# A change to a kernel

A Trainium2 kernel in raw Bass for eight cores. Each change is traced through the code before it is run; then its result is given, and at the end why.

## The inputs

From the reference program:

~~~python
D_MODEL = 1024
BATCH = 16
SEQ = 2048
DEPTH = 1
RET_HEADS = 4
RET_DK = 256
RET_DV = 512
RET_QK_W = RET_HEADS * RET_DK
RET_V_W = RET_HEADS * RET_DV
RET_CHUNK = 128
ROPE_BASE = 10000.0
POOL_WINDOWS = (2, 4, 8, 16)
POOL_GROUPS = 4
POOL_GROUP_W = 256
POOL_W = POOL_GROUPS * POOL_GROUP_W
IN_SIZES = (RET_QK_W, RET_QK_W, RET_V_W, RET_V_W, POOL_W, D_MODEL, D_MODEL)
IN_W = sum(IN_SIZES)
D_FF = 2816
N_MOD = 9
EPS = 1e-6
def setup_inputs(seed: int = 0) -> dict:
    key = jax.random.key(seed)
    ks = jax.random.split(key, 20)
    f = jnp.float32
    def nrm(k, shape, s):
        return jax.random.normal(k, shape, f) * s
    L, D = DEPTH, D_MODEL
    return {
        "x": nrm(ks[0], (BATCH, SEQ, D), 1.0),
        "c": nrm(ks[1], (BATCH, D), 1.0),
        "ada_w": nrm(ks[2], (L, D, N_MOD * D), 0.5 * D ** -0.5),
        "ada_b": nrm(ks[3], (L, N_MOD * D), 0.01),
        "norm_ffn1": 1.0 + nrm(ks[4], (L, D), 0.02),
        "ffn1_w13": nrm(ks[5], (L, D, 2 * D_FF), D ** -0.5),
        "ffn1_w2": nrm(ks[6], (L, D_FF, D), D_FF ** -0.5),
        "norm_mix": 1.0 + nrm(ks[7], (L, D), 0.02),
        "w_in": nrm(ks[8], (L, D, IN_W), D ** -0.5),
        "ret_gn_w": 1.0 + nrm(ks[9], (L, RET_V_W), 0.02),
        "w_ret_branch": nrm(ks[10], (L, RET_V_W, D), RET_V_W ** -0.5),
        "pool_lin": nrm(ks[11], (L, POOL_GROUPS, POOL_GROUP_W, POOL_GROUP_W), POOL_GROUP_W ** -0.5),
        "pool_scale": 1.0 + nrm(ks[12], (L, POOL_W), 0.1),
        "w_pool_branch": nrm(ks[13], (L, POOL_W, D), POOL_W ** -0.5),
        "w_out": nrm(ks[14], (L, D, D), D ** -0.5),
        "norm_ffn2": 1.0 + nrm(ks[15], (L, D), 0.02),
        "ffn2_w13": nrm(ks[16], (L, D, 2 * D_FF), D ** -0.5),
        "ffn2_w2": nrm(ks[17], (L, D_FF, D), D_FF ** -0.5),
        "norm_final": 1.0 + nrm(ks[18], (D,), 0.02),
    }
~~~

## The kernel

This version passes the check below. Parts that the changes do not touch are left out, as marked.

~~~python
import numpy as np
from contextlib import ExitStack
import concourse.bass as bass
import concourse.mybir as mybir
from concourse.bass_utils import run_bass_kernel_spmd
F32 = mybir.dt.float32
BF16 = mybir.dt.bfloat16
U8 = mybir.dt.uint8
AF = mybir.ActivationFunctionType
ALU = mybir.AluOpType
NCORES = 8
D = 1024
SEQ = 2048
BPC = 2
T = 512
NT = SEQ // T
NTILES = BPC * NT
# ... lines 18 to 24 left out
def _consts():
    half = 128
    inv = (1.0 / (10000.0 ** (np.arange(half, dtype=np.float32) / half))).astype(np.float32)
# ... lines 28 to 31 left out
    cs = np.stack([cosT.reshape(128, NT, T), sinT.reshape(128, NT, T)], axis=0).transpose(2, 1, 0, 3)
# ... lines 33 to 46 left out
    cst = np.concatenate([ident, mask.reshape(128, 512), kdec, epst, rcfix.reshape(128, 64)], axis=1).astype(np.float32)
    cdec = [float(np.exp(lg[h] * 128.0)) for h in range(4)]
    return np.ascontiguousarray(cs), cst, cdec
C_ID, C_MASK, C_KDEC, C_EPS, C_RC, C_END = 0, 128, 640, 644, 648, 712
V_GN, V_PS, V_FIN = 104, 120, 96
class Fill:
    def __init__(self, seq, bank, use):
        self.seq, self.bank, self.use = seq, bank, use
        self.full = seq + 1
        self.free = use + 1
class Banks:
# ... lines 58 to 62 left out
    def take(self, *key, bank=None):
# ... lines 64 to 66 left out
        elif bank == "high":
# ... lines 68 to 76 left out
def build_program():
    cs_np, cst_np, cdec = _consts()
    nc = bass.Bass("TRN2", target_bir_lowering=False)
    def din(name, shape, dt=F32):
        return nc.dram_tensor(name, list(shape), dt, kind="ExternalInput").ap()
# ... lines 82 to 85 left out
    w13_d = [din("ffn1_w13", [11, 4, 128, 1024]), din("ffn2_w13", [11, 4, 128, 1024])]
    w2_d = [din("ffn1_w2", [8, 4, 128, 704]), din("ffn2_w2", [8, 4, 128, 704])]
    win_d = din("w_in", [18, 4, 128, 1024])
    wr_d = din("w_ret", [8, 128, 16, 128])
    pl_d = din("pool_lin_t", [128, 4, 2, 256])
    wp_d = din("w_pool", [4, 128, 2, 1024])
    wo_d = din("w_out", [2, 4, 128, 1024])
    cs_d = din("cossin", [NT, 128, 2, T])
    cst_d = din("cst", [128, C_END])
    out_d = nc.dram_tensor("out", [NTILES, 128, 8, T], F32, kind="ExternalOutput").ap()
    def scr(name, shape):
        return nc.dram_tensor(name, list(shape), BF16, kind="Internal").ap()
    s13 = [scr("s13_0", [11, 128, 4096]), scr("s13_1", [11, 128, 4096])]
    s2 = [scr("s2_0", [8, 128, 2816]), scr("s2_1", [8, 128, 2816])]
    sin_s = scr("s_in", [18, 128, 4096])
    sr = scr("s_r", [8, 128, 16, 128])
    sp_s = scr("s_p", [2, 128, 4096])
    so_s = scr("s_o", [2, 128, 4096])
    xs_d = nc.dram_tensor("x_between", [NTILES, 128, 8, T], F32, kind="Internal").ap()
# ... lines 105 to 108 left out
    def sb(off, shape, dt):
# ... lines 110 to 114 left out
        elif len(shape) == 3:
            ap = ap.rearrange("p (a b c) -> p a b c", a=shape[0], b=shape[1])
        return ap
    def psf(f, c0=0, c1=512):
        return pst[f.bank][:, c0:c1]
    def psh(f, c0=0, c1=1024):
        return pst[f.bank][:, :].bitcast(BF16)[:, c0:c1]
    stF = sb(32768, (4, 2, 512), F32)
    stB = sb(49152, (4, 2, 512), BF16)
    hT = [sb(57344, (8, 512), BF16), sb(65536, (8, 512), BF16)]
    cosv = sb(73728, (512,), F32)
    sinv = sb(75776, (512,), F32)
    cossin = sb(73728, (2, 512), F32)
    cst = sb(77824, (C_END,), F32)
# ... lines 129 to 133 left out
    Asc = sb(M0 + 1664, (3, 2, 8), F32)
# ... lines 135 to 150 left out
    xT = [sb(0, (8, 512), F32), sb(16384, (8, 512), F32), sb(32768, (8, 512), F32), ar(16384, (8, 512), F32)]
# ... lines 152 to 163 left out
    plT = sb(73728, (4, 2, 256), BF16)
# ... lines 165 to 171 left out
    rsd = ar(57344, (512,), F32)
# ... lines 173 to 175 left out
    v_tok = ar(16384, (4, 2048), BF16)
    sgT = ar(32768, (16, 512), BF16)
    rtmp = [[ar(32768 + 8192 * j + 2048 * i, (512,), F32) for i in range(4)] for j in range(2)]
    kd = ar(49152, (4, 256), BF16)
    S_sb = [ar(51200, (512,), BF16), ar(52224, (512,), BF16)]
# ... lines 181 to 189 left out
    def sem(name):
        return es.enter_context(nc.semaphore(name))
    full = sem("psum_full")
    free = [sem(f"bank_free{i}") for i in range(8)]
# ... lines 194 to 196 left out
    s_mods = sem("mod_scales")
    s_ada = [sem(f"ada_buffer{i}") for i in range(6)]
    s_ad = sem("ada_product")
# ... lines 200 to 203 left out
    s_plT = sem("pool_lin_loaded")
# ... lines 205 to 209 left out
    for name, n in (("w13_0", 11), ("w2_0", 8), ("in", 18), ("o", 2), ("w13_1", 11), ("w2_1", 8)):
# ... lines 211 to 213 left out
    s_xs = [[sem(f"x{j}_half{i}_stored") for i in range(2)] for j in range(4)]
    s_cs = sem("cos_sin_loaded")
    s_out = sem("out_stored")
    s_sq = sem("squares")
    s_sum = sem("squares_added")
    s_rsd = sem("rms_reciprocal")
    s_xn = sem("x_normed")
    s_h = sem("h_written")
# ... lines 222 to 228 stand in the diff
    s_vq = sem("head_var_eps")
    s_sq4 = sem("head_std")
    s_rcp = sem("head_reciprocal")
    s_rs4 = sem("head_scale")
# ... lines 233 to 242 left out
    ps = Banks()
    stages = ([("J", p) for p in range(NTILES // 2)] + [("M", t) for t in range(NTILES)]
              + [("F", t) for t in range(NTILES)])
    def early_norm(kind, t):
        return (t - 1, 3) if kind == "F" and t else None
    def late_norms(kind, t):
        if kind == "J":
            return [(2 * t + 2, 0), (2 * t + 3, 0)] if t < 3 else [(0, 1)]
        if kind == "M":
# ... lines 252 to 262 left out
    def normed_at(j, dc):
        return xT[2 + j[0]][:, dc, :] if job[j] < 2 else tmpn[dc % 2]
    def up_order(p):
        first = [(0, 0), (1, 0), (0, 1), (1, 1)] if p == 0 else []
        return first + [(blk, j) for blk in range(len(first) // 2, 11) for j in range(2)]
# ... lines 268 to 283 left out
    for kind, t in stages:
        if kind in "JF":
            l = 0 if kind == "J" else 1
            for blk in range(11):
                loads.append(((t, f"w13_{l}", blk), rows(s13[l][blk], 8), (8, 512)))
            for ds in range(8):
                loads.append(((t, f"w2_{l}", ds), rows(s2[l][ds], NS), (NS, 128)))
        else:
            for blk in range(18):
                loads.append(((t, "in", blk), rows(sin_s[blk], 8), (8, 512)))
            for blk in range(4):
                loads.append(((t, "r", blk), sr[2 * blk:2 * blk + 2].rearrange("h p e c -> p h e c"), (2, 16, 128)))
            for blk in range(2):
                loads.append(((t, "p", blk), rows(sp_s[blk], 8), (8, 512)))
            for blk in range(2):
# ... lines 299 to 315 stand in the diff
    ada_before = [max([i for i in range(j) if ada_buffer[i] == ada_buffer[j]], default=None) for j in range(72)]
    ada_loads = {}
    for j in range(16, 72):
        ada_loads.setdefault(ada_block[ada_before[j]] + 5 if ada_before[j] >= 16 else 0, []).append(j)
    ada_use = [ada_buffer[:j].count(ada_buffer[j]) for j in range(72)]
    @block.tensor
    def _(e):
        def begin(*key, bank=None):
            f = ps.take(*key, bank=bank)
            if f.use:
                e.wait_ge(free[f.bank], f.use)
# ... lines 327 to 333 left out
        def evacuated(*key):
            f = ps[key]
            e.wait_ge(free[f.bank], f.free)
        def norm_sum(j):
            f = begin("norm", *j)
            if j in by_pe:
                for dc in range(8):
                    e.wait_ge(s_sq, 8 * job[j] + dc + 1)
                    i = e.matmul(psf(f), lhsT=onesb, rhs=sq[:, dc, :], start=dc == 0, stop=dc == 7)
            else:
                e.wait_ge(s_sum, 7 * nth_sum[j] + 7)
                i = e.matmul(psf(f), lhsT=onesb, rhs=sqsumb, start=True, stop=True)
            i.then_inc(full, 1)
        def up(t, l, blk, w, sl):
            s = 2 * blk + sl
            for half in range(2):
                f = begin("up", t, l, s, half)
                for dc in range(8):
                    if s == 0 and half == 0:
                        e.wait_ge(s_h, 8 * nth_norm[t, 2 * l] + dc + 1)
                    c0 = half * 256 + sl * 128
                    i = e.matmul(psf(f), lhsT=w[:, dc, c0:c0 + 128], rhs=hT[t % 2][:, dc, :], start=dc == 0, stop=dc == 7)
                i.then_inc(full, 1)
            return f
        def down(t, l, ds, w, hidden):
            f = begin("down", t, l, ds)
            for s in range(NS):
                if ds == 0:
                    evacuated("up", t, l, s, 1)
                i = e.matmul(psf(f), lhsT=w[:, s, :], rhs=hidden(s), start=s == 0, stop=s == NS - 1)
            i.then_inc(full, 1)
            return f
        def fold_pool(g):
            e.wait_ge(s_wps, 2 * g + 2)
            if g == 0:
                e.wait_ge(s_plT, 16)
            for cc in range(2):
                for n in range(2):
                    f = begin("fold", g, cc, n)
                    for jj in range(2):
                        i = e.matmul(psf(f), lhsT=plT[:, g, jj, cc * 128:(cc + 1) * 128],
                                     rhs=wpb[:, jj, n * 512:(n + 1) * 512], start=jj == 0, stop=jj == 1)
                    i.then_inc(full, 1)
        def ffn_pair(p):
            late = late_norms("J", p)
            for n, (blk, j) in enumerate(up_order(p)):
                w = weights(p, "w13_0", blk)
# ... lines 381 to 386 left out
                done_with(p, "w13_0", blk, f)
            for ds in range(8):
                w = weights(p, "w2_0", ds)
                for j in range(2):
# ... lines 391 to 397 stand in the diff
            early, late = early_norm("F", t), late_norms("F", t)
            for blk in range(11):
                w = weights(t, "w13_1", blk)
                for sl in range(2):
# ... lines 402 to 404 left out
                done_with(t, "w13_1", blk, f)
            for ds in range(8):
                w = weights(t, "w2_1", ds)
                f = down(t, 1, ds, w, lambda s: hid[:, s, :])
                done_with(t, "w2_1", ds, f)
                if ds == 0 and late:
                    norm_sum(late[0])
        def mixer(t):
            h = hT[t % 2]
            held = {}
            def project(name, i, blk0, bank=None):
# ... lines 416 to 419 left out
                for dc in range(8):
                    if name == "q" and i == 0:
                        e.wait_ge(s_h, 8 * nth_norm[t, 1] + dc + 1)
                    m = e.matmul(psf(f), lhsT=held[name][:, dc, i % 4 * 128:(i % 4 + 1) * 128], rhs=h[:, dc, :],
                                 start=dc == 0, stop=dc == 7)
                m.then_inc(full, 1)
# ... lines 426 to 431 stand in the diff
                for fc in range(8):
                    m = e.transpose(psh(f, fc * 128, (fc + 1) * 128), kT[:, fc, c * 128:(c + 1) * 128], identb)
                m.then_inc(full, 1)
            def scores(c, bank):
                f = begin("score", t, c, bank=bank)
                cs = slice(c * 128, (c + 1) * 128)
                for hd in range(4):
                    for fi in range(2):
                        fc = 2 * hd + fi
                        m = e.matmul(psf(f, hd * 128, (hd + 1) * 128), lhsT=kT[:, fc, cs], rhs=qT[:, fc, cs],
                                     start=fi == 0, stop=fi == 1)
                m.then_inc(full, 1)
            def heads_out(c):
                k = 4 * t + c
                for hd in range(4):
                    f = begin("o", t, c, hd, bank=hd)
                    if hd == 0:
# ... lines 449 to 464 stand in the diff
                    f = begin("st", t, c, hd, dc, bank="high")
                    e.matmul(psf(f), lhsT=kd[:, hd, dc * 128:(dc + 1) * 128],
                             rhs=v_tok[:, c, hd * 512:(hd + 1) * 512], start=True, stop=True).then_inc(full, 1)
            def heads_transposed(c, u, bank):
                f = begin("ot", t, c, u, bank=bank)
                for hd in (2 * u, 2 * u + 1):
                    evacuated("o", t, c, hd)
                    for e4 in range(4):
                        k = 4 * (hd - 2 * u) + e4
                        m = e.transpose(psh(f, k * 128, (k + 1) * 128), on_t[c % 2][:, hd, e4 * 128:(e4 + 1) * 128],
# ... lines 475 to 480 left out
            for nb in range(4):
                w = weights(t, "in", 4 + nb)
                for c in range(4):
                    f = begin("v", t, 4 * nb + c)
                    for dc in range(8):
                        m = e.matmul(psf(f), lhsT=h[:, dc, c * 128:(c + 1) * 128], rhs=w[:, dc, :],
# ... lines 487 to 489 left out
                if nb == 0:
                    norm_sum(late_norms("M", t)[0])
# ... lines 492 to 521 left out
            for blk in range(4):
                w = weights(t, "r", blk)
                for dl in range(2):
# ... lines 525 to 527 left out
                    for ec in range(16):
                        m = e.matmul(psf(f), lhsT=w[:, dl, ec, :], rhs=sgT[:, ec, :], start=ec == 0, stop=ec == 15)
                    m.then_inc(full, 1)
                done_with(t, "r", blk, f)
            for blk in range(2):
                w = weights(t, "p", blk)
                for dl in range(4):
                    f = begin("yp", t, 4 * blk + dl)
                    for kc in range(8):
                        if blk == 0 and dl == 0 and kc % 2 == 0:
                            if t % NT:
                                e.wait_ge(s_pd, 4 * t + kc // 2 + 1)
                            else:
                                e.wait_ge(s_pf, 4 * (t // NT) + kc // 2 + 1)
                        m = e.matmul(psf(f), lhsT=w[:, kc, dl * 128:(dl + 1) * 128], rhs=pooledT[:, kc, :],
# ... lines 543 to 545 left out
            for blk in range(2):
                w = weights(t, "o", blk)
                for dl in range(4):
                    f = begin("wo", t, 4 * blk + dl)
                    for kc in range(8):
                        if blk == 0 and dl == 0:
                            e.wait_ge(s_mg, 8 * t + kc + 1)
                        m = e.matmul(psf(f), lhsT=w[:, kc, dl * 128:(dl + 1) * 128], rhs=merged[:, kc, :],
# ... lines 554 to 558 left out
        for kind, t in stages:
            if kind == "J":
                ffn_pair(t)
            elif kind == "M":
# ... lines 563 to 567 left out
    def _(e):
        at = 0
        def ring_load():
# ... lines 571 to 574 left out
            if t == 0:
# ... lines 576 to 578 left out
                elif name == "p":
# ... lines 580 to 584 left out
        def ada_load(j):
            if ada_use[j]:
                e.wait_ge(s_ad, 2 * ada_before[j] + 2)
            e.dma_start(out=adab[ada_buffer[j]], in_=adaw_d[j]).then_inc(s_ada[ada_buffer[j]], 16)
        def wr_load(i):
            if i:
                e.wait_ge(s_wrs, i)
            else:
                e.wait_ge(s_ad, 2 * 72)
            e.dma_start(out=wrf, in_=wr_d[i]).then_inc(s_wrl, 16)
        def wr_store(i):
            e.wait_ge(s_wrs, i + 1)
            e.dma_start(out=sr[i], in_=wrb[i % 2]).then_inc(s_wrst[i % 2], 16)
        def wp_load(g):
            if g:
                e.wait_ge(s_wps, 2 * g)
            else:
                e.wait_ge(s_wrs, 8)
            e.dma_start(out=wpf, in_=wp_d[g]).then_inc(s_wpl, 16)
        def fold_store(g):
            for cc in range(2):
                kc = 2 * g + cc
                for n in range(2):
                    f = ps["fold", g, cc, n]
                    e.wait_ge(free[f.bank], f.free)
                e.dma_start(out=sp_s[:, :, kc * 512:(kc + 1) * 512].rearrange("b p c -> p b c"),
                            in_=wfold[:, cc, :].rearrange("p (b c) -> p b c", b=2)).then_inc(s_wfst, 16)
        def x_load(j, half):
            t, n = j
            b = xbuf(j)
            if n == 2 and t >= 2:
                e.wait_ge(s_fo, 8 * nth_final[t - 2, 3] + 4 * half + 4)
            elif x_use(j) > 1:
                e.wait_ge(s_xs[b][half], 16 * (x_use(j) - 1))
            if n:
                e.wait_ge(s_xs[xbuf((t, n - 1))][half], 16 * x_use((t, n - 1)))
            src = xs_d if n else x_d
            e.dma_start(out=xT[b][:, 4 * half:4 * half + 4, :], in_=src[t][:, 4 * half:4 * half + 4, :]).then_inc(
                s_x[b][half], 16)
        def x_store(j, half):
            t, n = j
            b = xbuf(j)
            f = ps["wo", t, 4 * half + 3] if n else ps["down", t, 0, 4 * half + 3]
            e.wait_ge(free[f.bank], f.free)
            e.dma_start(out=xs_d[t][:, 4 * half:4 * half + 4, :], in_=xT[b][:, 4 * half:4 * half + 4, :]).then_inc(
                s_xs[b][half], 16)
        def beside(k, n):
            kind, t = stages[k]
            before = stages[k - 1] if k else None
            if before and before[0] == "J" and n in (0, 4):
                for j in range(2):
                    x_store((2 * before[1] + j, 0), n // 4)
            if before and before[0] == "M" and n in (3, 4):
                x_store((before[1], 1), n - 3)
            if before and before[0] == "F":
# ... lines 640 to 642 left out
                if n in (10, 12):
                    for j in late_norms(kind, t):
                        x_load(j, (n - 10) // 2)
            elif n in (5, 6):
                for j in late_norms(kind, t):
                    x_load(j, n - 5)
            if kind == "J":
# ... lines 650 to 677 stand in the diff
        for k, (kind, t) in enumerate(stages):
            if kind == "M":
                if t:
                    e.wait_ge(s_rt, 8 * t)
                    e.wait_ge(s_ro, 16 * t)
                else:
                    f = ps["fold", 3, 1, 1]
                    e.wait_ge(full, f.full)
                e.dma_start(out=cossin, in_=cs_d[t % NT]).then_inc(s_cs, 16)
            for n in range(26 if kind == "M" else 19):
                if k or n >= 2:
                    ring_load()
                beside(k, n)
        for dc in range(8):
            store(NTILES - 1, dc)
        e.wait_ge(s_out, 16 * 8 * NTILES)
    @block.scalar
    def _(e):
        def square(j, dc):
# ... lines 697 to 701 left out
            e.activation(out=sq[:, dc, :] if j in by_pe else sqf[dc % 3], in_=xT[xbuf(j)][:, dc, :], func=AF.Square, bias=0.0,
                         scale=1.0).then_inc(s_sq, 1)
# ... lines 704 to 707 left out
        def root(j):
            f = ps[("norm",) + j]
            if job[j]:
# ... lines 711 to 713 left out
                else:
                    e.wait_ge(s_xn, 8 * nth_norm[before] + 8)
            e.wait_ge(full, f.full)
            e.activation(out=rsd, in_=psf(f), func=AF.Sqrt, bias=EPS, scale=1.0).then_inc(free[f.bank], 1)
# ... lines 718 to 723 stand in the diff
            f = ps["up", t, l, s, 0]
            e.wait_ge(full, f.full)
            if last:
                g = ps[last]
                e.wait_ge(free[g.bank], g.free)
            e.activation(out=dst, in_=psf(f), func=AF.Silu, bias=0.0, scale=1.0).then_inc(free[f.bank], 1)
        def folded(g):
# ... lines 731 to 734 left out
            for cc in range(2):
                for n in range(2):
                    f = ps["fold", g, cc, n]
                    e.wait_ge(full, f.full)
                    e.copy(out=wfold[:, cc, n * 512:(n + 1) * 512], in_=psf(f)).then_inc(free[f.bank], 1)
        def ffn_pair(p):
            late = late_norms("J", p)
            done = []
            for n, (blk, j) in enumerate(up_order(p)):
                for sl in range(2):
                    step, t, s = 2 * n + sl, 2 * p + j, 2 * blk + sl
                    silu(t, 0, s, sa2[step % 2], done[step - 2] if step >= 2 else None)
                    done.append(("up", t, 0, s, 1))
                    if p == 0 and step == 1:
                        root((1, 0))
                    if p == 0 and step in (2, 3):
                        for dc in range(4 * step - 8, 4 * step - 4):
                            affine((1, 0), dc)
                    if 20 <= step < 28:
                        square_next(late[0], step - 20)
                    if step == 33:
                        root(late[0])
                    if 34 <= step < 42 and len(late) > 1:
                        square_next(late[1], step - 34)
            if late[0][1] == 1:
                e.wait_ge(s_mods, 3)
            for q in range(16):
                f = ps["down", 2 * p + q % 2, 0, q // 2]
                e.wait_ge(full, f.full)
# ... lines 764 to 770 stand in the diff
                        root(late[1])
                    if 7 <= q < 11:
                        affine(late[1], 2 * q - 14)
                        affine(late[1], 2 * q - 13)
        def ffn(t):
# ... lines 776 to 782 left out
            for ds in range(8):
                if late and ds:
                    affine(late[0], ds - 1)
                if late and ds == 7:
                    affine(late[0], 7)
                f = ps["down", t, 1, ds]
                e.wait_ge(free[f.bank], f.free)
                square((t, 3), ds)
                if late and ds == 0:
                    root(late[0])
        def mixer(t):
            late = late_norms("M", t)[0]
            for dc in range(8):
                square_next(late, dc)
            if t == 0:
                for half in range(2):
                    e.wait_ge(s_xs[3][half], 16 * 2)
            for i in range(16):
# ... lines 801 to 803 left out
                e.copy(out=v_tok[:, c, nb * 512:(nb + 1) * 512], in_=psf(f)).then_inc(free[f.bank], 1)
                if i == 5:
                    root(late)
                if i >= 8:
                    if late == (0, 2) and i == 8:
                        e.wait_ge(s_mods, 5)
                    affine(late, i - 8)
            def gate(i):
                f = ps["g", t, i]
                e.wait_ge(full, f.full)
                e.activation(out=sgT[:, i, :], in_=psf(f), func=AF.Silu, bias=0.0, scale=1.0).then_inc(free[f.bank], 1)
            def pool_in(i):
# ... lines 816 to 820 left out
                e.copy(out=U[g % 2][:, i % 2, 16:528], in_=psf(f)).then_inc(free[f.bank], 1)
            def sigmoid(name, dst, i):
                f = ps[name, t, i]
                e.wait_ge(full, f.full)
                e.activation(out=dst[:, i, :], in_=psf(f), func=AF.Sigmoid, bias=0.0, scale=1.0).then_inc(
                    free[f.bank], 1)
            def fill(c, i):
                if c < 2:
                    gate(8 * c + i)
                elif 2 <= i < 6:
# ... lines 831 to 833 left out
            def head_norm(c, hd):
# ... lines 835 to 839 left out
                e.activation(out=on_t[c % 2][:, hd, :], in_=psf(f), func=AF.Identity, scale=rs4[:, hd:hd + 1],
                             bias=nb4[:, hd:hd + 1]).then_inc(free[f.bank], 1)
            for c in range(4):
# ... lines 843 to 845 left out
                e.activation(out=sq4, in_=vq4, func=AF.Sqrt, bias=0.0, scale=1.0).then_inc(s_sq4, 1)
# ... lines 847 to 857 left out
        e.activation(out=cb_flat, in_=cb_flat, func=AF.Silu, bias=0.0, scale=1.0).then_inc(s_cact, 1)
        for dc in range(8):
            square_next((0, 0), dc)
        root((0, 0))
        e.wait_ge(s_mods, 1)
        for dc in range(8):
            affine((0, 0), dc)
        for dc in range(8):
            square_next((1, 0), dc)
        for kind, t in stages:
            if kind == "J":
                ffn_pair(t)
            elif kind == "M":
# ... lines 871 to 875 left out
    def _(e):
# ... lines 877 to 885 left out
        def recip(j):
            f = ps[("norm",) + j]
            e.wait_ge(free[f.bank], f.free)
            e.reciprocal(out=rsd, in_=rsd).then_inc(s_rsd, 1)
        def final(j, dc):
            if dc == 0:
                e.wait_ge(s_rsd, job[j] + 1)
                if nth_final[j]:
                    e.wait_ge(s_out, 16 * 8 * nth_final[j])
            e.scalar_tensor_tensor(out=ofin[:, dc, :], in0=xT[xbuf(j)][:, dc, :], scalar=vecT[:, V_FIN + dc:V_FIN + dc + 1],
                                   in1=rsd, op0=ALU.mult, op1=ALU.mult).then_inc(s_fo, 1)
        def ada(j):
            buf = ada_buffer[j]
            e.wait_ge(s_ada[buf], 16 * (ada_use[j] + 1))
            for b in range(BPC):
                n = 2 * j + b
                if n >= 2:
                    e.wait_ge(s_ad, n - 1)
                e.scalar_tensor_tensor(out=junk[b], in0=adab[buf], scalar=1.0, in1=cb[:, b, :], op0=ALU.mult,
                                       op1=ALU.mult, accum_out=modR[:, b, j:j + 1]).then_inc(s_ad, 1)
# ... lines 906 to 908 left out
            e.wait_ge(s_ad, 2 * j + 2)
            e.tensor_tensor(out=modT[:, :, 8 * i:8 * i + 8], in0=modR[:, :, 8 * i:8 * i + 8],
                            in1=vecT[:, 8 * i:8 * i + 8].unsqueeze(1).broadcast_to([128, 2, 8]),
                            op=ALU.add).then_inc(s_ms, 1)
            e.wait_ge(s_ms, i + 1)
            if i % 3 == 1:
                e.scalar_tensor_tensor(out=Asc[:, n, :, :], in0=modT[:, :, 8 * i:8 * i + 8], scalar=1.0,
                                       in1=vecT[:, 72 + 8 * n:80 + 8 * n].unsqueeze(1).broadcast_to([128, 2, 8]),
                                       op0=ALU.add, op1=ALU.mult).then_inc(s_mods, 1)
            elif i % 3 == 2:
                e.tensor_scalar(out=Gsc[:, n, :, :], in0=modT[:, :, 8 * i:8 * i + 8],
                                scalar1=0.5 if n != 1 else 1.0, scalar2=None, op0=ALU.mult).then_inc(s_mods, 1)
        def scale_w_ret(i):
# ... lines 922 to 924 left out
            e.tensor_tensor(out=wrb[i % 2], in0=wrf, in1=vecT[:, V_GN:V_GN + 16].unsqueeze(2).broadcast_to([128, 16, 128]),
                            op=ALU.mult).then_inc(s_wrs, 1)
        def scale_w_pool(g):
            e.wait_ge(s_wpl, 16 * (g + 1))
            if g:
                f = ps["fold", g - 1, 1, 1]
                e.wait_ge(full, f.full)
            else:
                e.wait_ge(s_wrst[0], 16 * 4)
            for jj in range(2):
                e.tensor_scalar(out=wpb[:, jj, :], in0=wpf[:, jj, :],
                                scalar1=vecT[:, V_PS + 2 * g + jj:V_PS + 2 * g + jj + 1],
                                scalar2=None, op0=ALU.mult).then_inc(s_wps, 1)
        def product(t, l, s, silu, dst):
            f, g = ps["up", t, l, s, 0], ps["up", t, l, s, 1]
            e.wait_ge(free[f.bank], f.free)
            e.wait_ge(full, g.full)
            e.tensor_tensor(out=dst, in0=silu, in1=psf(g), op=ALU.mult).then_inc(free[g.bank], 1)
        def residual(t, l, ds):
            x = xT[xbuf((t, 2 * l))]
            f = ps["down", t, l, ds]
            e.wait_ge(full, f.full)
            e.scalar_tensor_tensor(out=x[:, ds, :], in0=psf(f), scalar=Gsc[:, 2 * l, t // NT, ds:ds + 1], in1=x[:, ds, :],
                                   op0=ALU.mult, op1=ALU.add).then_inc(free[f.bank], 1)
        def ffn_pair(p):
            late = late_norms("J", p)
            def between(step):
                if ada_at(p, step) is not None:
# ... lines 953 to 960 stand in the diff
                    product(2 * p + j, 0, s, sa2[step % 2], hid2[j][s])
                    if p == 0 and step == 1:
                        recip((1, 0))
                    if 20 <= step < 28:
                        add_square(late[0], step - 20)
                    if step == 34:
                        recip(late[0])
                    if 34 <= step < 42 and len(late) > 1:
                        add_square(late[1], step - 34)
                    between(step)
            if p == 0:
                e.wait_ge(s_mods, 2)
# ... lines 973 to 977 left out
        def ffn(t):
# ... lines 979 to 987 left out
            for ds in range(8):
                residual(t, 1, ds)
                if late and ds == 0:
                    recip(late[0])
                if ds and t + 1 < NTILES:
                    add_square((t, 3), ds - 1)
            if t + 1 < NTILES:
                add_square((t, 3), 7)
        def rope(t, name, j):
            for hd in range(4):
# ... lines 998 to 1001 left out
                if n >= 2:
                    e.wait_ge(s_ro, 2 * (n - 1))
                e.tensor_tensor(out=r[0], in0=psf(f1), in1=cosv, op=ALU.mult)
                e.tensor_tensor(out=r[1], in0=psf(f2), in1=sinv, op=ALU.mult).then_inc(s_rt, 1)
                e.tensor_tensor(out=r[2], in0=psf(f1), in1=sinv, op=ALU.mult).then_inc(free[f1.bank], 1)
                e.tensor_tensor(out=r[3], in0=psf(f2), in1=cosv, op=ALU.mult).then_inc(free[f2.bank], 1)
                if name == "k":
                    for dc in ((), (0, 1), (2, 3), (4, 5, 6, 7))[hd]:
                        add_square(late_norms("M", t)[0], dc)
        def mixer(t):
# ... lines 1012 to 1022 stand in the diff
                    free[f.bank], 1)
            def head_stats(c):
                k = 4 * t + c
                def aggregate(hd):
                    e.wait_ge(s_bs, 4 * k + hd + 1)
                    e.bn_aggr(out=mv[:, hd, :], in_=st6[:, hd, :]).then_inc(s_bn, 1)
                for hd in range(4):
                    f = ps["o", t, c, hd]
                    e.wait_ge(full, f.full)
                    e.bn_stats(out=st6[:, hd, :], in_=psf(f)).then_inc(s_bs, 1)
# ... lines 1033 to 1038 left out
                e.tensor_tensor(out=vq4, in0=mv[:, :, 1], in1=cst[:, C_EPS:C_EPS + 4], op=ALU.add).then_inc(s_vq, 1)
            def head_scales(c):
                k = 4 * t + c
                e.wait_ge(s_sq4, k + 1)
                if k:
                    f = ps["o", t, c - 1, 3] if c else ps["o", t - 1, 3, 3]
                    e.wait_ge(free[f.bank], f.free)
                e.reciprocal(out=rs4, in_=sq4).then_inc(s_rcp, 1)
                e.wait_ge(s_rcp, k + 1)
                e.scalar_tensor_tensor(out=nb4, in0=mv[:, :, 0], scalar=-1.0, in1=rs4, op0=ALU.mult,
# ... lines 1049 to 1064 stand in the diff
                e.tensor_copy(out=stB[:, hd, :, :], in_=stF[:, hd, :, :]).then_inc(s_stb, 1)
            def gated(c, u):
                f = ps["ot", t, c, u]
                sg = sgT[:, 8 * u:8 * u + 8, c * 128:(c + 1) * 128]
                if c == 0:
                    g = ps["g", t, 8 * u + 7]
                    e.wait_ge(free[g.bank], g.free)
                e.wait_ge(full, f.full)
                e.tensor_tensor(out=sg, in0=psh(f).rearrange("p (a b) -> p a b", a=8), in1=sg, op=ALU.mult).then_inc(
                    free[f.bank], 1)
            def pooled(g):
                w = WINDOWS[g]
                e.wait_ge(s_pw, 4 * t + g + 1)
                e.scalar_tensor_tensor(out=pooledT[:, 2 * g:2 * g + 2, :], in0=ptmp[g % 2][:, :, 16:528], scalar=1.0 / w,
                                       in1=U[g % 2][:, :, 16:528], op0=ALU.mult, op1=ALU.subtract).then_inc(s_pd, 1)
            e.wait_ge(s_cs, 16 * (t + 1))
            rope(t, "q", 0)
            rope(t, "k", 1)
            recip(late_norms("M", t)[0])
# ... lines 1084 to 1108 left out
            for i in range(8):
# ... lines 1110 to 1112 left out
                e.wait_ge(free[g.bank], g.free)
                e.tensor_tensor(out=t2[:, i, :], in0=psf(f), in1=sig_ar[:, i, :], op=ALU.mult).then_inc(free[f.bank], 1)
            for i in range(8):
# ... lines 1116 to 1118 left out
                e.wait_ge(free[g.bank], g.free)
                if i >= 2:
                    e.wait_ge(s_mg, 8 * t + i - 1)
                if i == 0:
                    g = ps["yr", t, 7]
                    e.wait_ge(free[g.bank], g.free)
                e.tensor_tensor(out=t1[i % 2], in0=psf(f), in1=sig_ap[:, i, :], op=ALU.mult).then_inc(free[f.bank], 1)
                e.wait_ge(free[f.bank], f.free)
                e.tensor_tensor(out=merged[:, i, :], in0=t1[i % 2], in1=t2[:, i, :], op=ALU.add).then_inc(s_mg, 1)
            for ds in range(8):
                f = ps["wo", t, ds]
                e.wait_ge(full, f.full)
                e.scalar_tensor_tensor(out=x[:, ds, :], in0=psf(f), scalar=Gsc[:, 1, b, ds:ds + 1], in1=x[:, ds, :],
                                       op0=ALU.mult, op1=ALU.add).then_inc(free[f.bank], 1)
        e.wait_ge(s_const, 48)
        e.tensor_copy(out=identb, in_=cst[:, C_ID:C_ID + 128]).then_inc(s_id, 1)
        e.memset(onesb, 1.0 / D).then_inc(s_id, 1)
# ... lines 1136 to 1143 stand in the diff
            elif kind == "M":
                mixer(t)
            else:
                ffn(t)
        recip((NTILES - 1, 3))
        for dc in range(8):
            final((NTILES - 1, 3), dc)
    @block.gpsimd
    def _(e):
        def conv(src, dst, name, blks):
# ... lines 1154 to 1172 stand in the diff
            for dc in range(8):
                if n >= 2:
                    e.wait_ge(s_h, 8 * n + dc - 1)
                e.tensor_tensor(out=normed_at(j, dc), in0=xT[xbuf(j)][:, dc, :], in1=rsd, op=ALU.mult).then_inc(s_xn, 1)
        def mixer(t):
            b, tt = t // NT, t % NT
            for j, dst in enumerate((qT, kT)):
                name = "qk"[j]
                for hd in range(4):
                    n = 4 * (2 * t + j) + hd
                    r = rtmp[n % 2]
                    e.wait_ge(s_rt, n + 1)
                    e.tensor_tensor(out=dst[:, 2 * hd, :], in0=r[0], in1=r[1], op=ALU.subtract).then_inc(s_ro, 1)
                    f2 = ps[name, t, 2 * hd + 1]
# ... lines 1187 to 1201 stand in the diff
            n_add = 0
            def halo_in(g):
                if g == 0:
                    e.wait_ge(s_h, 8 * nth_norm[late_norms("M", t)[0]] + 8)
                if g >= 2:
                    e.wait_ge(s_pd, 4 * t + g - 1)
                    if tt == 0:
                        e.wait_ge(s_pf, 4 * b + g - 1)
                if t:
                    e.wait_ge(s_us, 4 * (t - 1) + g + 1)
# ... lines 1212 to 1218 stand in the diff
                e.wait_ge(free[f.bank], f.free)
                e.wait_ge(s_uh, 4 * t + g + 1)
                e.tensor_copy(out=Uh[:, 2 * g:2 * g + 2, :], in_=Ug[:, :, 512:528]).then_inc(s_us, 1)
                cur = Ug
# ... lines 1223 to 1241 left out
                if tt == 0:
# ... lines 1243 to 1245 left out
                    fix = cst[:, C_RC + g * 16:C_RC + (g + 1) * 16].unsqueeze(1).broadcast_to([128, 2, 16])
                    e.tensor_tensor(out=t16, in0=cur[:, :, 16:32], in1=fix, op=ALU.mult).then_inc(s_pfx, 1)
                    e.wait_ge(s_pfx, 4 * b + g + 1)
                    e.wait_ge(s_pd, 4 * t + g + 1)
                    e.tensor_tensor(out=pooledT[:, 2 * g:2 * g + 2, 0:16], in0=t16, in1=Ug[:, :, 16:32],
                                    op=ALU.subtract).then_inc(s_pf, 1)
# ... lines 1252 to 1273 stand in the diff
    return nc, (cs_np, cst_np)
_CACHE = {}
def kernel(x, c, ada_w, ada_b, norm_ffn1, ffn1_w13, ffn1_w2, norm_mix, w_in, ret_gn_w, w_ret_branch, pool_lin,
           pool_scale, w_pool_branch, w_out, norm_ffn2, ffn2_w13, ffn2_w2, norm_final):
# ... lines 1278 to 1280 left out
    nc, (cs, cst) = _CACHE["nc"]
# ... lines 1282 to 1294 left out
    shared = {
# ... lines 1296 to 1302 left out
        "cossin": cs, "cst": cst,
# ... lines 1304 to 1315 left out
~~~

## The check

Each version is built for the chip and then run in the instruction-level simulator with its race detector on. The run must end, and the outputs must be finite and agree with the reference within bounds. A version can fail by a data race, a semaphore race, a deadlock, NaN or inf, wrong values, a read of memory that it has not written, or a refusal by the build. The simulator fills memory that was never written with NaN and refuses most reads of bytes that still belong to an earlier tile.

## Change 1, to the kernel above

~~~diff
--- before.py
+++ after.py
@@ -222,7 +222,6 @@
     s_fo = sem("final_written")
     s_rt = sem("rope_products")
     s_ro = sem("rope_out")
-    s_zero = sem("state_zeroed")
     s_stb = sem("state_bf16")
     s_bs = sem("head_bn_stats")
     s_bn = sem("head_stats")
@@ -299,17 +298,21 @@
                 loads.append(((t, "o", blk), rows(so_s[blk], 8), (8, 512)))
     slot_of = {key: i for i, (key, _, _) in enumerate(loads)}
     used_up_to = {}
+    def copies(k, hd):
+        return 4 * (k - k // 16) + hd + 1
     def shift(n, b, dc):
         return modT[:, b, 3 * n * 8 + dc:3 * n * 8 + dc + 1]
     def ada_at(p, step):
         first = 16 if p == 0 else 24 * p
-        if p < 3 and step % 5 == 3 and step < 40:
+        if p == 0 and step % 4 == 0 and 8 <= step < 40:
+            return first + step // 4 - 2
+        if p in (1, 2) and step % 5 == 3 and step < 40:
             return first + step // 5
         if p in (1, 2) and step >= 44:
             return first + 8 + step - 44
         return None
     def wret_at(p, step):
-        return step // 4 if p == 3 and step % 4 == 3 and step < 32 else None
+        return step // 5 if p == 3 and step % 5 == 3 and step < 40 else None
     ada_buffer = [j % 6 if j < 16 else j % 2 for j in range(72)]
     ada_block = {ada_at(p, step): 19 * p + (step // 4 if step < 44 else 11 + (step - 44) // 2)
                  for p in range(3) for step in range(60)}
@@ -391,7 +394,7 @@
                     f = down(2 * p + j, 0, ds, w, lambda s: hid2[j][s])
                     if ds == 0 and j == 0 and len(late) > 1:
                         norm_sum(late[1])
-                    if p == 3 and j == 0 and ds % 2 == 0:
+                    if p == 3 and j == 1 and ds % 2 == 0:
                         fold_pool(ds // 2)
                 done_with(p, "w2_0", ds, f)
         def ffn(t):
@@ -426,6 +429,8 @@
                 if i % 4 == 3:
                     done_with(t, "in", blk, f)
             def k_tokens(c, bank):
+                if (4 * t + c) % 16 == 15:
+                    return
                 f = begin("kt", t, c, bank=bank)
                 if c == 0:
                     e.wait_ge(s_ro, 16 * (t + 1))
@@ -449,16 +454,17 @@
                         evacuated("score", t, c)
                         if c == 0:
                             evacuated("v", t, 15)
-                            e.wait_ge(s_zero, 2 * (t // NT + 1))
-                    e.matmul(psf(f), lhsT=S_sb[c % 2][:, hd * 128:(hd + 1) * 128],
-                             rhs=v_tok[:, c, hd * 512:(hd + 1) * 512], start=True, stop=False)
-                    for dc in range(2):
-                        if k and dc == 0:
-                            e.wait_ge(s_stb, 4 * (k - 1) + hd + 1)
+                    m = e.matmul(psf(f), lhsT=S_sb[c % 2][:, hd * 128:(hd + 1) * 128],
+                                 rhs=v_tok[:, c, hd * 512:(hd + 1) * 512], start=True, stop=k % 16 == 0)
+                    for dc in range(2 if k % 16 else 0):
+                        if dc == 0:
+                            e.wait_ge(s_stb, copies(k - 1, hd))
                         m = e.matmul(psf(f), lhsT=qT[:, 2 * hd + dc, c * 128:(c + 1) * 128], rhs=stB[:, hd, dc, :],
                                      start=False, stop=dc == 1)
                     m.then_inc(full, 1)
             def state_add(c, hd):
+                if (4 * t + c) % 16 == 15:
+                    return
                 if hd == 0:
                     evacuated("kt", t, c)
                 for dc in range(2):
@@ -650,28 +656,34 @@
                 for j in ada_loads.get(19 * t + n, []):
                     ada_load(j)
                 if t == 3:
-                    if 4 <= n < 12:
-                        wr_load(n - 4)
-                    if 5 <= n < 13:
-                        wr_store(n - 5)
-                    if n in (13, 15, 17, 18):
-                        wp_load({13: 0, 15: 1, 17: 2, 18: 3}[n])
-                    if n in (17, 18):
-                        fold_store(n - 17)
-            if kind == "M" and t == 0 and n in (1, 3):
-                fold_store(2 + n // 2)
+                    for i in range(8):
+                        if n == (4 if i == 0 else (5 * i - 2) // 4 + 5):
+                            wr_load(i)
+                        if n == (5 * i + 3) // 4 + 5:
+                            wr_store(i)
+                    if n in (14, 16, 18):
+                        wp_load(n // 2 - 7)
+                    if n == 17:
+                        fold_store(0)
+            if kind == "M" and t == 0:
+                if n == 1:
+                    wp_load(3)
+                if n in (0, 2, 4):
+                    fold_store(1 + n // 2)
         def store(t, dc):
             e.wait_ge(s_fo, 8 * nth_final[t, 3] + dc + 1)
             e.dma_start(out=out_d[t][:, dc, :], in_=ofin[:, dc, :]).then_inc(s_out, 16)
         for o, i in ((cb_flat, c_d.partition_broadcast(128)), (cst, cst_d), (vecT, vecs_d)):
             e.dma_start(out=o, in_=i).then_inc(s_const, 16)
-        for j in range(6):
+        for j in range(4):
             ada_load(j)
         for half in range(2):
             x_load((0, 0), half)
-        for j in range(6, 16):
+        for j in range(4, 14):
             ada_load(j)
         ring_load()
+        for j in range(14, 16):
+            ada_load(j)
         for half in range(2):
             x_load((1, 0), half)
         ring_load()
@@ -718,6 +730,10 @@
         def affine(j, dc):
             t, n = j
             e.wait_ge(s_xn, 8 * nth_norm[j] + dc + 1)
+            if j == (0, 0):
+                e.activation(out=hT[0][:, dc, :], in_=normed_at(j, dc), func=AF.Identity, scale=1.0,
+                             bias=shift(0, 0, dc)).then_inc(s_h, 1)
+                return
             e.activation(out=hT[t % 2][:, dc, :], in_=normed_at(j, dc), func=AF.Identity, scale=Asc[:, n, t // NT, dc:dc + 1],
                          bias=shift(n, t // NT, dc)).then_inc(s_h, 1)
         def silu(t, l, s, dst, last):
@@ -764,7 +780,7 @@
                 if q < 4:
                     affine(late[0], 2 * q)
                     affine(late[0], 2 * q + 1)
-                if p == 3 and q % 4 == 1:
+                if p == 3 and q % 4 == 2:
                     folded(q // 4)
                 if len(late) > 1:
                     if q == 5:
@@ -953,8 +969,8 @@
                     ada(ada_at(p, step))
                 if wret_at(p, step) is not None:
                     scale_w_ret(wret_at(p, step))
-                if p == 3 and step in (40, 47, 51, 55):
-                    scale_w_pool((40, 47, 51, 55).index(step))
+                if p == 3 and step in (43, 48, 52, 56):
+                    scale_w_pool((43, 48, 52, 56).index(step))
             for n, (blk, j) in enumerate(up_order(p)):
                 for sl in range(2):
                     step, s = 2 * n + sl, 2 * blk + sl
@@ -1012,11 +1028,12 @@
             b = t // NT
             x = xT[t % 2]
             def decayed_keys(c):
-                f = ps["kt", t, c]
-                e.wait_ge(full, f.full)
-                e.tensor_tensor(out=kd, in0=psh(f).rearrange("p (a b) -> p a b", a=4),
-                                in1=cst[:, C_KDEC:C_KDEC + 4].unsqueeze(2).broadcast_to([128, 4, 256]),
-                                op=ALU.mult).then_inc(free[f.bank], 1)
+                if (4 * t + c) % 16 != 15:
+                    f = ps["kt", t, c]
+                    e.wait_ge(full, f.full)
+                    e.tensor_tensor(out=kd, in0=psh(f).rearrange("p (a b) -> p a b", a=4),
+                                    in1=cst[:, C_KDEC:C_KDEC + 4].unsqueeze(2).broadcast_to([128, 4, 256]),
+                                    op=ALU.mult).then_inc(free[f.bank], 1)
                 f = ps["score", t, c]
                 e.wait_ge(full, f.full)
                 e.tensor_tensor(out=S_sb[c % 2], in0=psf(f), in1=cst[:, C_MASK:C_MASK + 512], op=ALU.mult).then_inc(
@@ -1049,16 +1066,25 @@
                                        op1=ALU.mult).then_inc(s_rs4, 1)
             def state(c, hd):
                 k = 4 * t + c
+                if k % 16 == 15:
+                    return
                 for dc in range(2):
                     f = ps["st", t, c, hd, dc]
                     e.wait_ge(full, f.full)
-                    if c == 0 and hd == 0 and dc == 0:
-                        e.wait_ge(s_zero, 2 * (b + 1))
-                    if k:
-                        e.wait_ge(s_stb, 4 * (k - 1) + hd + 1)
+                    if k % 16 == 0:
+                        if k:
+                            e.wait_ge(s_stb, copies(k - 2, hd))
+                        else:
+                            for half in range(2):
+                                e.wait_ge(s_xs[2][half], 16 * 2)
+                        e.tensor_copy(out=stF[:, hd, dc, :], in_=psf(f)).then_inc(free[f.bank], 1)
+                        continue
+                    e.wait_ge(s_stb, copies(k - 1, hd))
                     e.scalar_tensor_tensor(out=stF[:, hd, dc, :], in0=stF[:, hd, dc, :], scalar=cdec[hd], in1=psf(f),
                                            op0=ALU.mult, op1=ALU.add).then_inc(free[f.bank], 1)
             def state_copy(c, hd):
+                if (4 * t + c) % 16 == 15:
+                    return
                 for dc in range(2):
                     f = ps["st", t, c, hd, dc]
                     e.wait_ge(free[f.bank], f.free)
@@ -1136,8 +1162,14 @@
         e.wait_ge(s_cact, 1)
         for j in range(16):
             ada(j)
-            if j == 10:
+            if j == 7:
                 recip((0, 0))
+        for dc in range(8):
+            if dc == 0:
+                e.wait_ge(s_mods, 1)
+                e.wait_ge(s_rsd, 1)
+            e.scalar_tensor_tensor(out=normed_at((0, 0), dc), in0=xT[0][:, dc, :], scalar=Asc[:, 0, 0, dc:dc + 1], in1=rsd,
+                                   op0=ALU.mult, op1=ALU.mult).then_inc(s_xn, 1)
         for kind, t in stages:
             if kind == "J":
                 ffn_pair(t)
@@ -1154,19 +1186,13 @@
             for blk in blks:
                 e.dma_start(out=dst[blk].rearrange("p (q r) -> p q r", q=4),
                             in_=src[blk].rearrange("q p r -> p q r")).then_inc(s_conv[name, blk], 16)
-        def cast_for_mixer(i):
-            if i < 18:
-                conv(win_d, sin_s, "in", [i])
-            elif i == 18:
-                e.wait_ge(s_ad, 2 * 72)
-                e.dma_start(out=plT, in_=pl_d).then_inc(s_plT, 16)
+        def cast_at(i):
+            if i < 2:
+                conv(wo_d, so_s, "o", [i])
+            elif i < 13:
+                conv(w13_d[1], s13[1], "w13_1", [i - 2])
             elif i < 21:
-                conv(wo_d, so_s, "o", [i - 19])
-        def cast_for_ffn2(i):
-            if i < 11:
-                conv(w13_d[1], s13[1], "w13_1", [i])
-            elif i < 19:
-                conv(w2_d[1], s2[1], "w2_1", [i - 11])
+                conv(w2_d[1], s2[1], "w2_1", [i - 13])
         def normed(j):
             n = nth_norm[j]
             e.wait_ge(s_rsd, job[j] + 1)
@@ -1187,15 +1213,8 @@
                     e.wait_ge(free[f2.bank], f2.free)
                     e.tensor_tensor(out=dst[:, 2 * hd + 1, :], in0=r[2], in1=r[3], op=ALU.add).then_inc(s_ro, 1)
             if tt == 0:
-                if t == 0:
-                    for half in range(2):
-                        e.wait_ge(s_xs[2][half], 16 * 2)
                 if t:
-                    e.wait_ge(s_stb, 16 * t)
-                    e.wait_ge(full, ps["o", t - 1, 3, 3].full)
                     e.wait_ge(s_us, 4 * t)
-                e.memset(stF, 0.0).then_inc(s_zero, 1)
-                e.memset(stB, 0.0).then_inc(s_zero, 1)
                 e.memset(Uh, 0.0).then_inc(s_uz, 1)
                 e.wait_ge(s_uz, b + 1)
             normed(late_norms("M", t)[0])
@@ -1212,7 +1231,7 @@
                 e.tensor_copy(out=U[g % 2][:, :, 0:16], in_=Uh[:, 2 * g:2 * g + 2, :]).then_inc(s_uh, 1)
             halo_in(0)
             halo_in(1)
-            cast_for_ffn2(3 * t)
+            cast_at(3 * t)
             for g, wdt in enumerate(WINDOWS):
                 Ug = U[g % 2]
                 f = ps["u", t, 2 * g + 1]
@@ -1252,22 +1271,26 @@
                 if g < 2:
                     halo_in(g + 2)
                 else:
-                    cast_for_ffn2(3 * t + g - 1)
-        conv(w13_d[0], s13[0], "w13_0", range(2))
+                    cast_at(3 * t + g - 1)
+        conv(w13_d[0], s13[0], "w13_0", [0])
+        e.wait_ge(s_ad, 2 * 5)
+        conv(w13_d[0], s13[0], "w13_0", [1])
         e.wait_ge(s_ad, 2 * 10)
         conv(w13_d[0], s13[0], "w13_0", range(2, 11))
         conv(w2_d[0], s2[0], "w2_0", range(8))
-        normed((0, 0))
         normed((1, 0))
         for kind, t in stages:
             if kind == "M":
                 mixer(t)
                 continue
-            if kind == "J" and t:
-                for i in range(8):
+            if kind == "J" and t in (1, 2):
+                for i in range(9):
                     blk, j = up_order(t)[2 * i]
                     e.wait_ge(full, ps["up", 2 * t + j, 0, 2 * blk, 1].full)
-                    cast_for_mixer(8 * t - 8 + i)
+                    conv(win_d, sin_s, "in", [9 * t - 9 + i])
+            if (kind, t) == ("J", 3):
+                e.wait_ge(s_ad, 2 * 72)
+                e.dma_start(out=plT, in_=pl_d).then_inc(s_plT, 16)
             for j in late_norms(kind, t):
                 normed(j)
     es.close()
~~~

### Trace

1. Hunks, in order.
- Semaphore list: `s_zero` goes.
- Tables: `copies(k, hd)` is new; `ada_at` for p = 0 moves to steps 8, 12, …, 36; `wret_at` moves to steps 3, 8, …, 38.
- Tensor `ffn_pair`: `fold_pool` moves from j == 0 to j == 1.
- Tensor mixer: `k_tokens` and `state_add` skip k % 16 == 15; `heads_out` drops the state product at k % 16 == 0.
- Sync `beside`: new stages for `wr_load`, `wr_store`, `wp_load`, `fold_store`; `wp_load(3)` and three fold stores go into ("M", 0).
- Sync prologue: ada loads split 4 / 10 / 2 around `x_load` and `ring_load`.
- Scalar: `affine((0, 0))` uses scale 1.0; `folded` moves to q % 4 == 2.
- Vector: `scale_w_pool` at steps 43, 48, 52, 56; state by copy at k % 16 == 0; normalisation of (0, 0) added.
- GpSimd: state memsets and `normed((0, 0))` go; casts are reordered.

2. Prologue. Could the new ada order block? `ada_load(13)` reuses buffer 1 and waits `s_ad` >= 2*7+2 = 16, met after vector's `ada(7)`. `recip((0, 0))` follows j == 7 and needs only the squares of x (0, 0), whose loads stand before `ada_load(4)`. `ada_load(14)` waits 18, which comes after the recip. The GpSimd wait `2 * 5` needs ada 0 to 4. Nothing here waits on something behind it.

3. Normalisation of (0, 0) on vector. `s_mods` >= 1 and `s_rsd` >= 1 order Asc and rsd. The operands are SBUF tiles plus a per-partition [128, 1] scalar. The result x·Asc·rsd then gets `shift(0, 0, dc)` on scalar, the same formula as before. `s_xn` now has two incrementers: vector 1..8, then GpSimd for (1, 0). GpSimd's eight need `s_rsd` >= 2, from `recip((1, 0))`, which waits for `root((1, 0))`; scalar runs that after `affine((0, 0), 7)` has passed `s_xn` >= 8. So the two groups cannot mix, and rsd is not overwritten early.

4. `ada_at`, p = 0. Steps 8, 12, 36 give j = 16, 17, 23; p = 1 starts at 24 and p = 2 ends at 71, so all 56 occur once. j = 18 is used at step 16 and is loaded at block 2+5 = 7, a gap of three blocks. The earlier table had such gaps too: j = 19 at step 18 (block 4) loaded at 7. `s_mods` >= 2 after the up steps needs j = 23, at step 36. The ring's slot count stands in lines left out.

5. `wret_at`. Loads fall at n = 4, 5, 7, 8, 9, 10, 12, 13 and stores at n = 5, 7, 8, 9, 10, 12, 13, 14. In the i loop, `wr_store(i-1)` precedes `wr_load(i)` at one n, and both wait `s_wrs` >= i, from vector step 5(i-1)+3. Store 7 waits step 38. Vector's waits point to loads already placed ahead, with at most four blocks between use and load, as in the old table.

6. Pool fold, first two groups. `wp_load(0)` at n = 14 waits `s_wrs` >= 8; `scale_w_pool(0)` at step 43 takes it. PE's fold 0 follows the down of ds 0, j 1, and scalar's `folded(0)` at q = 2 follows it. `wp_load(1)` at n = 16 waits `s_wps` >= 2; n = 17 does `fold_store(0)`; n = 18 does `wp_load(2)`, which waits `s_wps` >= 4. Steps 48 and 52 consume them.

7. Pool fold, last group. Who supplies `wp_load(3)`? In the new `beside`:
`if kind == "M" and t == 0:` / `if n == 1: wp_load(3)`.
So the sync queue issues it inside stage ("M", 0), at n = 1. The old code issued it at n = 18 of ("J", 3). What does the sync queue do on entry to that stage? The unchanged stage loop says, for kind "M" and t == 0:
`f = ps["fold", 3, 1, 1]` / `e.wait_ge(full, f.full)`
before the cossin DMA, and only then comes `for n in range(26 ...)` with `ring_load()` and `beside(k, n)`. The queue therefore waits for fold 3 before it can reach `wp_load(3)`.

8. Can `full` reach that value otherwise? `full` counts PSUM fills, one per `then_inc(full, 1)` on PE, and f.full is seq + 1 of the last fill of fold 3. PE reaches it through `fold_pool(3)`, whose first line is `e.wait_ge(s_wps, 2 * g + 2)` = 8. `s_wps` goes up twice per `scale_w_pool`, so 8 needs `scale_w_pool(3)`, at step 56. That begins `e.wait_ge(s_wpl, 16 * (g + 1))` = 64. `s_wpl` goes up 16 per `wp_load`; loads 0, 1, 2 give 48. The fourth load is behind the sync wait.
Cycle: sync waits for PE's fold 3, PE waits for vector's scale 3, vector waits for sync's load 3. No other printed call of `wp_load` exists, and each engine here runs its own stream in program order, so nothing steps round it. PE cannot issue later fills to raise `full` either, since it is stopped in `fold_pool(3)`.

9. Is the guarding wait possibly gone in the new version? No hunk touches it: the sync hunk ends in the prologue, at `x_load((1, 0), half)` and the following `ring_load()`, and the loop stands after that. The wait guards cossin (73728) against plT, which shares that address, so it is meaningful where it stands.

10. `fold_store(1)` at ("M", 0), n = 0 is also behind the same wait. `wfold` is one buffer, so `folded(2)` must have some wait on the store of group 1; lines 731 to 734 are left out, so no claim is made about it. It could only add a second loop.

11. Remaining places, briefly. State: at k = 0 vector's copy waits `s_xs[2]` >= 32, the wait taken over from GpSimd's memset. `copies(k, hd)` at k = 14 gives 4*14+hd+1, and at k = 16 (16-1 = 15) gives 4*15+hd+1, so skipping k = 15 keeps the count dense. For k = 16 the copy waits `copies(14, hd)`, its own previous state copy. `stop=k % 16 == 0` closes the single matmul. The decayed product at k = 15 is unused, because the next sequence restarts. Casts: 9*2 = 18 blocks of "in" over J 1 and 2; the mixer's `cast_at` covers o, w13_1 and w2_1 over 0..20. None of this is reached before the stall in ("J", 3), except the casts of "in".

12. Weighing. The start-up changes and the w_ret schedule close on the printed lines. The one fault found is the cycle of steps 7 and 8; it depends on no timing and arises in every schedule, at the end of the last J stage and before any mixer. It is expected to show as a deadlock, found by the simulator stopping.

Verdict before the run: it deadlocks (chance of passing: 2 in 100).

### Result

The version deadlocked.

~~~text
DeadlockException: Deadlock detected!
simulate(): machine quiescent with 5 timeline(s) still parked — deadlock:
  Core 0: PE waits for DVE, DVE waits for SP, SP waits for PE.
  Core 0: PE is stuck at I-5087 (EventSemaphore, just before kernel.py:377): w_pool_scaled (Sem127) is 6 and must be >= 8. DVE I-26608 (TensorScalarPtr, kernel.py:951) would add 1, but comes 2 instructions after I-26606, where DVE is stuck; 1 more instruction would add to it.
  Core 0: DVE is stuck at I-26606 (EventSemaphore, just before kernel.py:951): w_pool_loaded (Sem126) is 48 and must be >= 64. SP I-20924 (DMACopy, kernel.py:609) would add 16, but comes 19 instructions after I-20905, where SP is stuck.
  Core 0: SP is stuck at I-20905 (EventSemaphore, just before kernel.py:698): psum_full (Sem100) is 435 and must be >= 439. PE I-5090 (Matmult, kernel.py:377) would add 1, but comes 3 instructions after I-5087, where PE is stuck; 1706 more instructions would add to it.
  Core 0: ACT is stuck at I-22882 (EventSemaphore, just before kernel.py:755): folded_w_pool_stored (Sem128) is 32 and must be >= 64. SP I-20916 (DMACopy, kernel.py:616) would add 16, but comes 11 instructions after I-20905, where SP is stuck; 5 more instructions would add to it.
  Core 0: PL is stuck at I-31298 (EventSemaphore, just before kernel.py:1211): rope_products (Sem216) is 0 and must be >= 1. DVE I-26619 (TensorTensor, kernel.py:1021) would add 1, but comes 13 instructions after I-26606, where DVE is stuck; 63 more instructions would add to it.
~~~

## Trying a fix

Steps 7 and 8 found this cycle: SP wants `psum_full` 439, PE `w_pool_scaled` 8, DVE `w_pool_loaded` 64. ACT's wait for `folded_w_pool_stored` 64 confirms step 10. Both `wp_load(3)` and `fold_store(1)` must precede the stage's fold wait, which must keep guarding `plT`.

~~~diff
--- before.py
+++ after.py
@@ -664,10 +664,10 @@
                     if n in (14, 16, 18):
                         wp_load(n // 2 - 7)
-                    if n == 17:
-                        fold_store(0)
+                    if n in (17, 18):
+                        fold_store(n - 17)
+                    if n == 18:
+                        wp_load(3)
             if kind == "M" and t == 0:
-                if n == 1:
-                    wp_load(3)
-                if n in (0, 2, 4):
+                if n in (2, 4):
                     fold_store(1 + n // 2)
         def store(t, dc):
~~~

At n = 18 SP issues load 2, store 1, then load 3, which waits only for scale 2 at step 52; that needs load 2 and fold 1, both available. Fold 3 can then fill before the cossin wait. Store 2 stays at n = 2 of the mixer, so the unprinted ring depth and bank order matter. The mixer has not run yet, so left-out waits could hide another fault. A pass is likely. Chance of passing: 80 in 100.

The patched version passed the check.

The run confirms that the patch cures the cycle: the version passed (it was not run on a chip). The cause's "must precede" is shown for `wp_load(3)` only. For `fold_store(1)` it is a guess at the left-out bank choice, and no run tested that move alone. The patch gives up the later places of both calls and keeps `fold_store(2)` and `fold_store(3)` where the change put them.

## Why change 1 failed

The rule comes from the code: each engine runs its stream in order, so a wait cannot stand ahead of an instruction on which, through other engines, it depends. Before the change the wait at the stage head was safe because `wp_load(3)` was issued in ("J", 3), ahead of it. A chip would hang as well: the Trainium skill's page on debugging hangs lists unsatisfiable semaphore waits as a cause (not run).

The trace in hindsight. The forecast before the first run was right. Step 7 decided it, by setting the stage-head wait on fold 3 against the new place of `wp_load(3)`; step 8's numbers hold too.

Step 10 rested on left-out lines and left a doubt. The message settles that `folded(2)` waits for the store of group 1. Whether that closes a second loop through the banks no run shows, since the patched version moves `fold_store(1)` ahead of the wait together with the load. Step 4's ring slot count also stands in left-out lines. The patched version's run deadlocks on none of the reordered ada loads, w_ret stages or casts, and the new state path in the mixer, which the first run did not reach, passed as well.

To carry over. When an instruction is moved later in an engine's stream, list the waits that it now stands behind and follow each one back: if a count that the wait needs depends, through other engines, on the moved instruction, the stream blocks itself.
